# A change to a kernel

A Trainium2 kernel in Tile. Each change is traced through the code before it is run; then its result is given, and at the end why.

## The inputs

From the reference program:

~~~python
D_MODEL = 1024
BATCH = 1
SEQ = 1024
DEPTH = 1
N_META = 16
CHUNK = 64
META_PAD = (-N_META) % CHUNK
GLA_H = 4
GLA_DK = D_MODEL // 2 // GLA_H
GLA_DV = D_MODEL // GLA_H
GLA_LR = 16
GLA_TAU = 16.0
ML_H = 4
ML_DK = D_MODEL // 2 // ML_H
ML_DV = D_MODEL // ML_H
ML_CONV = 4
ML_F_BIAS = 3.0
D_FF = ((8 * D_MODEL // 3) + 127) // 128 * 128
FFN_CONV = 3
EPS = 1e-6
GLA_QK = GLA_H * GLA_DK
GLA_V = GLA_H * GLA_DV
ML_QK = ML_H * ML_DK
ML_V = ML_H * ML_DV
IN_SIZES = (GLA_QK, GLA_QK, GLA_V, GLA_V, GLA_LR,
            ML_QK, ML_QK, ML_V, ML_V, ML_H, ML_H,
            D_MODEL, D_MODEL)
N_IN = sum(IN_SIZES)
kernel_name = 'hybrid_gla_mlstm_convffn_meta'
_drawn_inputs = setup_inputs
def setup_inputs(seed: int = 0) -> dict:
    key = jax.random.key(seed)
    ks = jax.random.split(key, 24)
    nrm = lambda k, shape, s: jax.random.normal(k, shape, jnp.float32) * s
    f_off = sum(IN_SIZES[:10])
    b_in = nrm(ks[4], (DEPTH, N_IN), 0.02)
    b_in = b_in.at[:, f_off:f_off + ML_H].add(ML_F_BIAS)
    return {
        'x': jax.random.normal(ks[0], (BATCH, SEQ, D_MODEL), jnp.float32),
        'meta': nrm(ks[1], (N_META, D_MODEL), 1.0),
        'norm_mix': 1.0 + nrm(ks[2], (DEPTH, D_MODEL), 0.02),
        'w_in': nrm(ks[3], (DEPTH, D_MODEL, N_IN), D_MODEL ** -0.5),
        'b_in': b_in,
        'gla_w_gate': nrm(ks[5], (DEPTH, GLA_LR, GLA_QK), GLA_LR ** -0.5),
        'gla_b_gate': nrm(ks[6], (DEPTH, GLA_QK), 0.02),
        'gla_norm': 1.0 + nrm(ks[7], (DEPTH, GLA_DV), 0.02),
        'ml_conv_w': nrm(ks[8], (DEPTH, ML_CONV, 2 * ML_QK), ML_CONV ** -0.5),
        'ml_conv_b': nrm(ks[9], (DEPTH, 2 * ML_QK), 0.02),
        'ml_norm': 1.0 + nrm(ks[10], (DEPTH, ML_V), 0.02),
        'w_branch_gla': nrm(ks[11], (DEPTH, GLA_V, D_MODEL), GLA_V ** -0.5),
        'w_branch_ml': nrm(ks[12], (DEPTH, ML_V, D_MODEL), ML_V ** -0.5),
        'w_out': nrm(ks[13], (DEPTH, D_MODEL, D_MODEL), D_MODEL ** -0.5),
        'norm_ffn': 1.0 + nrm(ks[14], (DEPTH, D_MODEL), 0.02),
        'ffn_w_up': nrm(ks[15], (DEPTH, D_MODEL, 2 * D_FF), D_MODEL ** -0.5),
        'ffn_conv_w': nrm(ks[16], (DEPTH, FFN_CONV, 2 * D_FF), FFN_CONV ** -0.5),
        'ffn_conv_b': nrm(ks[17], (DEPTH, 2 * D_FF), 0.02),
        'ffn_w_down': nrm(ks[18], (DEPTH, D_FF, D_MODEL), D_FF ** -0.5),
        'norm_final': 1.0 + nrm(ks[19], (D_MODEL,), 0.02),
    }
def setup_inputs(seed=0):
    import zlib
    import numpy as np
    out = dict(_drawn_inputs(seed))
    spreads = {}
    factors = {'norm_mix': 3.16,
     'gla_b_gate': 8.0,
     'gla_norm': 8.0,
     'ml_conv_b': 64.0,
     'ml_norm': 64.0,
     'norm_ffn': 11.501,
     'ffn_conv_b': 11.531,
     'norm_final': 8.065}
    for name, (base, spread) in spreads.items():
        noise = np.random.default_rng([zlib.crc32(name.encode()), seed]).standard_normal(out[name].shape)
        drawn = base * np.exp(spread * noise) if base else spread * noise
        out[name] = __import__('jax').numpy.asarray(drawn.astype(out[name].dtype))
    for name, factor in factors.items():
        out[name] = (out[name] * factor).astype(out[name].dtype)
    return out
~~~

## The kernel

This version passes the check below. Parts that the changes do not touch are left out, as marked.

~~~python
from contextlib import ExitStack, nullcontext
from itertools import chain, islice
import concourse.bass as bass
import concourse.tile as tile
from concourse import mybir
from concourse._compat import with_exitstack
from concourse.masks import make_identity
F32 = mybir.dt.float32
F32R = mybir.dt.float32r
U8 = mybir.dt.uint8
AF = mybir.ActivationFunctionType
OP = mybir.AluOpType
PSUM = bass.MemoryType.PSUM
DRAM = bass.MemoryType.DRAM
P = 128
D = 1024
NM = 16
SEQ = 1024
T = NM + SEQ
NK = D // P
NP = SEQ + 2
T0 = NM - 2
NC = SEQ // P
H = 4
# ... lines 25 to 38 left out
def hybrid_kernel(ctx, tc, x, meta, norm_mix, w_in, b_in, gla_w_gate, gla_b_gate, gla_norm,
# ... lines 40 to 48 left out
    def hp(n):
        return tc.high_priority(offset=max(1, min(n, tc.cur_priority - floor[0])))
# ... lines 51 to 53 left out
    wp = wctx.enter_context(tc.tile_pool(name="wp", bufs=3))
# ... lines 55 to 105 left out
    PRI_W, PRI_E, PRI_Q, PRI_D, PRI_N, PRI_RAW = 2500, 2500, 600, 600, 400, 100
# ... lines 107 to 146 left out
    def proj_v(us, bB, slot, lo, done=lambda c, pt: None, groups=tuple((c,) for c in range(NC + 1))):
# ... lines 148 to 151 left out
        at = [(us[k // ks], k % ks) for k in range(NK)]
# ... lines 153 to 155 left out
        def product(c, k):
            t0 = NM + P * (c - 1)
            wH, wL = U.got[at[k][0]]
            x_ = ((xH, wH), (xH, wL), (xL, wH)) if c else ((xM, wH), (xM, wL))
            cols = slice(t0, t0 + P) if c else slice(48 * k, 48 * k + P)
            for i, (a, w) in enumerate(x_):
                nc.tensor.matmul(pts[c][:, :n], a[:, k, cols] if c else a[:, cols], w[:, at[k][1], :],
                                 start=(k == 0 and i == 0), stop=(k == NK - 1 and i == len(x_) - 1))
# ... lines 164 to 204 left out
    def v_units(s):
# ... lines 206 to 209 left out
        for k0, nk in ((0, 3), (3, 3), (6, 2)):
            parts = [(slice(0, DV), wsrc(w_in, k0, nk, O_GV, DV))]
            parts += [(slice(DV + p0, DV + p0 + n), wsrc(w_in, k0, nk, off, n)) for p0, off, n in SMALL]
            uv[0].append(U.add(parts, [P, nk, DV + NS], f"gv0_{k0}"))
# ... lines 214 to 234 left out
    def rows(dst, ap, off, n):
        small.append((dst, bass.AP(tensor=ap.tensor, offset=ap.offset + off, ap=[[P, n], [1, P]])))
# ... lines 237 to 239 left out
    at, nrow = [], 0
    for ap, off, n in segs:
        rows(va[nrow:nrow + n, :], ap, off, n)
        at.append(nrow)
# ... lines 244 to 247 left out
    for p0, off, n in SMALL:
        small.append((bsm[p0:p0 + n], bass.AP(tensor=b_in.tensor, offset=b_in.offset + off, ap=[[1, n], [1, 1]])))
# ... lines 250 to 273 left out
    def norm_x(i):
# ... lines 275 to 278 left out
        junk = xs.tile([P, D], F32, name=f"xj{i}", tag="of", bufs=1)
        nc.scalar.activation(junk[:n, :D], xt[:n, :D], AF.Square, accum_out=ss[:n])
        with hp(40):
# ... lines 282 to 287 left out
        for g in range(2):
# ... lines 289 to 293 left out
            for j in range(4):
                k = 4 * g + j
                turned.append(nc.tensor.transpose(tp[:, j, :n], xt[:n, k * P:(k + 1) * P], ident[:n, :n]))
# ... lines 297 to 304 left out
    def idle(n, w=256):
        with tc.issue_after(turned[-1].ins) if turned else nullcontext():
# ... lines 307 to 312 left out
    for g in range(2):
        turned.append(nc.tensor.matmul(gmix[:, 512 * g:512 * (g + 1)], ones, grow[:, 512 * g:512 * (g + 1)], start=True, stop=True))
# ... lines 315 to 370 left out
    rsc = dram.tile([2, H, T], F32, name="rsc")
# ... lines 372 to 403 left out
    def v_early():
        t = wp.tile([P, T], F32, name="v0a", tag="gst", bufs=1)[:, :4 * DV].rearrange("p (i n) -> p i n", n=DV)
        u = gp.tile([P, 2, NA], F32, name="v0b", tag="SA").rearrange("p a b -> p (a b)")[:, :4 * DV]
# ... lines 407 to 425 left out
        def done(c, pt):
            z = zs[c] = gp.tile([P, NS], F32, name=f"z{c}", tag="z", bufs=6)
            with hp(PRI_E):
# ... lines 429 to 459 left out
        at = lrs[4:8].rearrange("h (a b) -> h a b", b=w)
# ... lines 461 to 475 left out
    def load_r(s):
        heads[s]["r"] = []
        for j in range(2):
            r = hd.tile([P, T], F32, name=f"r{s}_{j}", tag="r", bufs=2)[:, :NP]
            nc.sync.dma_start(r, rdr[2 * s + j])
            heads[s]["r"].append(r)
# ... lines 482 to 492 left out
    def small_rows():
# ... lines 494 to 514 left out
        mp = chunks(m[:, NM - 1:NM - 1 + SEQ])[:, :, 0:1].to_broadcast([4, NC, P])
# ... lines 516 to 546 left out
    def post(s, o, om, sc, ncols):
# ... lines 548 to 552 left out
        if s < 3:
            ahead[s + 1].append(level(s + 1, 2))
# ... lines 555 to 558 left out
        for j in range(2):
# ... lines 560 to 575 left out
            oH = hd.tile([P, T], F32R, name=f"oH{s}_{j}", tag=("of", "oH")[j], bufs=1)[:, :NP]
            nc.scalar.activation(oH, r, AF.Copy)
            nc.vector.tensor_tensor(r, r, oH.bitcast(F32), OP.subtract)
            nc.sync.dma_start(osc[g, "H"][2 * h + j], oH.bitcast(F32))
            nc.sync.dma_start(osc[g, "L"][2 * h + j], r)
# ... lines 581 to 585 left out
    def decay(s):
        la = wtile(f"la{s}")
        pre = []
        for t0, n in TH_ALL:
            pt = ps.tile([P, 512], F32, name=f"pre{s}_{t0}", tag="s", bufs=3)
            decays["pre"] = nc.tensor.matmul(pt[:, :n], wg[:, P * s:P * (s + 1)], raw_s[:3 * NM, t0:t0 + n], start=True, stop=True)
            pre.append((pt[:, :n], slice(t0, t0 + n)))
# ... lines 593 to 596 left out
        if s == 0:
            with tc.issue_after(last.ins):
                last = nc.scalar.add_instruction(mybir.InstLoadActFuncSet(act_func_set_id=EXP_LN, name=nc.get_next_instruction_name()))
        with tc.issue_after(last.ins):
# ... lines 601 to 605 left out
    def level(s, b, between=None):
# ... lines 607 to 612 left out
        n = SEQ // (2 * b)
# ... lines 614 to 627 left out
        else:
# ... lines 629 to 633 left out
            nc.scalar.activation(pk[:, :SEQ], pk[:, :SEQ], AF.Exp, scale=1.0 / 16)
            for e, k, _ in early:
                nc.gpsimd.tensor_tensor(e, e, k, OP.mult)
        with tc.issue_after(between().ins) if between else nullcontext():
# ... lines 638 to 641 left out
    def gla(s):
# ... lines 643 to 647 left out
        Ac = [An[:, c // 2, :] if c % 2 else A[:, c, :] for c in range(NC)]
        def scores_diagonal():
            for g in range(2):
# ... lines 651 to 654 left out
                mark = nc.vector.copy_predicated(An if g else A.rearrange("p (i c) t -> p i c t", c=2)[:, :, 0, :],
                                                 lmask[0][:, None, :].to_broadcast([P, 4, P]), pt)
            return mark
        def turn():
            pt = ps.tile([P, 4, P], F32, name=f"sct{s}", tag="s", bufs=3)
            nc.tensor.matmul(pt, flip, A.rearrange("p (i c) t -> p i c t", c=2)[:, :, 1, :], start=True, stop=True)
# ... lines 661 to 666 left out
        def scores_large(pk, b):
            m = 64 // b
            pt = products(pk, b)
            for c in range(2):
                A2 = An if c else A.rearrange("p (i c) t -> p i c t", c=2)[:, :, 0, :]
# ... lines 672 to 675 left out
        def scores_small(pk, b):
            pt = products(pk, b)
            dst = A.rearrange("p (i c) (n h w) -> p i (c n) h w", c=2, h=2, w=b)[:, :, :, 1, :]
# ... lines 679 to 684 left out
        pks = ahead.pop(s, [])
        for b in LEVELS[len(pks):]:
            pks.append(level(s, b, (lambda: scores_small(pks.pop(0), b // 4)) if b > 2 else None))
            yield 2.3
        rows = small_rows() if s == 3 else iter(())
# ... lines 690 to 693 left out
        scores_large(pks.pop(0), 32)
        def rows_step(mark):
            with tc.issue_after(mark.ins), tc.issue_after(diagonal.ins):
                next(rows, None)
        rows_step(mark)
        yield 1.0
        pk = pks.pop(0)
        kh = wtile(f"kh{s}")
        bl = chunks(bcv)[:, :, P - 1:P]
        be = hd.tile([P, NC + 1], F32, name=f"be{s}", tag="be", bufs=2)
# ... lines 704 to 709 left out
        with tc.issue_after(small[0].ins):
# ... lines 711 to 723 left out
        nc.scalar.activation(qh[:, :SEQ], bcv, AF.Exp, scale=1.0 / 16)
        with tc.issue_after(diagonal.ins):
            nc.vector.tensor_tensor(qh[:, :SEQ], qh[:, :SEQ], qv, OP.mult)
        KT = hd.tile([P, T], F32, name=f"KT{s}", tag="of", bufs=1)
# ... lines 728 to 771 left out
        for c2 in range(NC // 2):
# ... lines 773 to 775 left out
            for i in range(2):
                c = 2 * c2 + i
                st.append(S)
                if c < NC - 1:
                    Sn = state(f"S{s}_{c}")
                    with hp(PRI_E):
# ... lines 782 to 804 left out
        for w in post(s, o, om[:, :DV], sc, [cc(C_GN + j) for j in range(2)]):
            yield w
            next(rows, None)
        for _ in rows:
            yield 0.5
    def mlstm(s):
# ... lines 811 to 815 left out
        nc.sync.dma_start(MB[:, :SEQ], rowb(rsc, h * T + NM, SEQ))
        WB = wtile(f"WB{s}")
        nc.sync.dma_start(WB[:, :SEQ], rowb(rsc, (H + h) * T + NM, SEQ))
# ... lines 819 to 824 left out
        kc = conv(hh["k"], 4 + h, "A", f"kc{s}")
# ... lines 826 to 828 left out
        with tc.issue_after(decays["rows"].ins):
# ... lines 830 to 837 left out
        nc.scalar.activation(wt[:, :SEQ], wt[:, :SEQ], AF.Exp, scale=-1.0)
        gp = hd.tile([P, NC], F32, name=f"gp{s}", tag="dl", bufs=2)
        nc.vector.tensor_copy(gp, chunks(WB[:, :SEQ])[:, :, P - 1])
        yield
        KT = hd.tile([P, T], F32, name=f"KT{s}", tag="of", bufs=1)
# ... lines 843 to 865 left out
        nc.vector.scalar_tensor_tensor(WB[:, :SEQ], qv, QS, WB[:, :SEQ], OP.mult, OP.mult)
# ... lines 867 to 920 left out
    for _ in kq_proj(0):
# ... lines 922 to 925 left out
    gp = gp_ctx.enter_context(tc.tile_pool(name="gp", bufs=1, side="right", reuse_waits="tile"))
    for tag, n in (("oA", 2), ("oB", 1), ("SA", 1), ("SB", 1), ("A22", 1)):
# ... lines 928 to 930 left out
    for p in range(2):
        n = (W0, W1)[p]
        for kk in range(2):
# ... lines 934 to 937 left out
            ra, rc, t12 = temp("ra", "oA", 2), temp("rc", "oB"), temp("t12", "SB")
            t34 = temp("t34", "A22")
# ... lines 940 to 942 left out
            nc.vector.tensor_tensor(t12[:, 0], rc[:, 0], ra[:, 0], OP.subtract)
            nc.vector.tensor_tensor(t34[:, 0], rc[:, 1], rc[:, 0], OP.subtract)
            nc.vector.tensor_tensor(t12[:, 1], rc[:, 1], t12[:, 0], OP.subtract)
            nc.vector.tensor_tensor(t34[:, 1], ra[:, 1], t12[:, 1], OP.subtract)
            for r0, t in ((0, t12), (8, t34)):
# ... lines 948 to 950 left out
    for _ in v_early():
# ... lines 952 to 954 left out
        for _ in merge_gate(j):
# ... lines 956 to 958 left out
    psG = psG_ctx.enter_context(tc.tile_pool(name="psG", bufs=1, space=PSUM, reuse_waits="tile"))
    for b in ("Y0", "Z0", "X1", "Y1", "Z1", "V0", "V1", "X0"):
# ... lines 961 to 965 left out
    def block_weights(q):
        off = GP[q][0]
        rg = wp.tile([P, NK, P], F32, name=f"gg{q}", tag="wr", bufs=2)
        nc.sync.dma_start(rg, wsrc(w_in, 0, NK, off, P))
        ru = wp.tile([P, NK, P], F32, name=f"gu{q}", tag="wr", bufs=2)
# ... lines 971 to 977 left out
        a["A11"], a["A12"] = two(rg, "A1")
        yield
        sa = gp.tile([P, NK, P], F32, name=f"gSA{q}", tag="SA")
        nc.vector.tensor_tensor(sa[:, 0:4], ru[:, 0:4], ru[:, 4:8], OP.add)
        nc.vector.tensor_tensor(sa[:, 4:8], rg[:, 0:4], ru[:, 0:4], OP.subtract)
        a["S1"], a["S3"] = two(sa, "SA")
        yield
        sb = gp.tile([P, NK, P], F32, name=f"gSB{q}", tag="SB")
        nc.vector.tensor_tensor(sb[:, 0:4], sa[:, 0:4], rg[:, 0:4], OP.subtract)
# ... lines 987 to 989 left out
        t = gp.tile([P, NK, P], F32R, name=f"gA22_{q}", tag="A22")
        a["A22"] = t[:, 0:4], t[:, 4:8]
# ... lines 992 to 996 left out
    X_ROWS = {"B11": (0, T0), "B21": (4, T0), "B22": (4, T0 + 512)}
    T_ROWS = {"T1": 0, "T2": 4, "T3": 8, "T4": 12}
    def gate_product(out, q, p, aname, bname, start, stop):
        aH, aL = GA[q][aname]
        n = (W0, W1)[p]
        for k in range(4):
# ... lines 1003 to 1007 left out
            for j, (a, b) in enumerate(((aH, bh), (aH, bl), (aL, bh))):
                nc.tensor.matmul(out[:, :n], a[:, k, :], b, start=start and k == 0 and j == 0,
                                 stop=stop and k == 3 and j == 2, skip_group_check=True)
    gout, first = {}, []
    def gate_piece(q, p):
        n, at = (W0, W1)[p], W0 * p
        V, X, Y, Z = (psG.tile([P, 512], F32, name=f"g{b}{q}_{p}", tag=f"{b}{p}") for b in "VXYZ")
# ... lines 1015 to 1020 left out
        e1, e2 = (oB[:, i, 256 * p:256 * p + 256] for i in range(2))
        h2 = slice(n - 256, n)
        gate_product(V, q, p, "A12", "B21", True, True)
        gate_product(X, q, p, "A11", "B11", True, True)
        with hp(PRI_E):
            nc.scalar.activation(g1, V[:, :n], AF.Copy)
            first.append(nc.vector.tensor_tensor(g1, X[:, :n], g1, OP.add))
        yield
        gate_product(Y, q, p, "S1", "T1", True, True)
        gate_product(Z, q, p, "S3", "T3", True, True)
        yield
        gate_product(X, q, p, "S2", "T2", False, True)
        with hp(PRI_E):
            nc.scalar.activation(u2, X[:, :n], AF.Copy)
            nc.vector.tensor_tensor(e2, Y[:, h2], u2[:, h2], OP.add)
            nc.vector.tensor_tensor(e2, Z[:, h2], e2, OP.add)
        yield
        gate_product(Y, q, p, "S4", "B22", False, True)
        gate_product(Z, q, p, "A22", "T4", False, True)
        with hp(PRI_E):
            nc.vector.tensor_tensor(e1, Y[:, h2], u2[:, h2], OP.add)
            nc.vector.tensor_tensor(g2, Z[:, :n], u2, OP.add)
        func, c = GP[q][3:]
        for i, e, g in ((1, e2, g2), (0, e1, g1)):
# ... lines 1045 to 1047 left out
    def gate_store(q):
        _, dst, i = GP[q][:3]
        oA, oB = gout.pop(q)
# ... lines 1051 to 1056 left out
    def weights_step(q):
        if q < len(GP):
            with hp(PRI_W if q == 0 else 1), tc.issue_after(first[0].ins) if q == 1 else nullcontext():
                next(gw[q])
# ... lines 1061 to 1063 left out
    V_PRODUCTS = {1: {"X": ("B11", "A11"), "V": ("B21", "A12"), "Y": ("T1", "S1"), "Z": ("T3", "S3")},
                  2: {"X": ("T2", "S2"), "Y": ("B22", "S4"), "Z": ("T4", "A22")}}
    V_OPS, V_BIAS, V_OUT, V_U2, V_RAW = {}, {}, {}, {}, {}
    def v_fetch(i):
# ... lines 1068 to 1073 left out
        raw = wp.tile([P, 2, 2 * DV], F32, name=f"vr{i}", tag="wr", bufs=2)
        nc.sync.dma_start(raw, w_in[:, off:off + 2 * DV].rearrange("(h k p) n -> p h k n", h=2, p=P)[:, :, k])
        a11, a12, a21, a22 = raw[:, 0, :DV], raw[:, 1, :DV], raw[:, 0, DV:], raw[:, 1, DV:]
        t = gp.tile([P, 2, DV], F32, name=f"vs{i}", tag="SA")
        h, l = (wp.tile([P, 4, DV], F32R, name=f"v{x}{i}", tag="w" + x) for x in "HL")
        def split(j, src):
            n = src.shape[1]
            nc.scalar.activation(h[:, j:j + n], src, AF.Copy)
            nc.vector.tensor_tensor(l[:, j:j + n], src, h[:, j:j + n].bitcast(F32), OP.subtract)
        nc.vector.tensor_tensor(t[:, 0], a21, a22, OP.add)
        if ph == 1:
            nc.vector.tensor_tensor(t[:, 1], a11, a21, OP.subtract)
            split(0, raw[:, :, :DV])
            names = ("A11", "A12", "S1", "S3")
            split(2, t)
            V_OPS[i] = {x: (h[:, j], l[:, j]) for j, x in enumerate(names)}
        else:
            nc.vector.tensor_tensor(t[:, 0], t[:, 0], a11, OP.subtract)
            nc.vector.tensor_tensor(t[:, 1], a12, t[:, 0], OP.subtract)
            split(0, t)
            split(2, raw[:, :, DV:])
            V_OPS[i] = {x: (h[:, j], l[:, j]) for j, x in enumerate(("S2", "S4", "A21", "A22"))}
            V_RAW[i] = raw[:, :, :DV]
    def v_product(i, t, b):
# ... lines 1098 to 1108 left out
        for j, (a, w) in enumerate(((xh, wh), (xh, wl), (xl, wh))):
            opens = ph == 1 and k == 0 and j == 0
            with tc.issue_after(V_OPEN[b, t % 2].ins) if opens and t > 1 else nullcontext():
                mm = nc.tensor.matmul(out, a, w, start=opens and t < 2, stop=k == 3 and j == 2, skip_group_check=True)
            if opens and t < 2:
                V_OPEN[b, t % 2] = mm
    V_BANKS, V_OPEN = {}, {}
    def v_meta(i):
# ... lines 1117 to 1120 left out
        with hp(1):
            nc.scalar.activation(m[:, 0:2], V_RAW[i], AF.Copy)
            nc.vector.tensor_tensor(m[:, 2:4], V_RAW[i], m[:, 0:2].bitcast(F32), OP.subtract)
        for h in range(2):
            c0 = 48 * (4 * h + k)
            for a, ws in enumerate(((m[:, h], m[:, 2 + h]), V_OPS[i][("A21", "A22")[h]])):
                for j, w in enumerate(ws):
                    opens = k == 0 and h == 0 and j == 0
                    with tc.issue_after(V_OPEN["m"].ins) if opens and a else nullcontext():
                        mm = nc.tensor.matmul(V_BANKS["m"][:, DV * a:DV * (a + 1)], xM[:, c0:c0 + P], w,
                                              start=opens and a == 0, stop=k == 3 and h == 1 and j == 1,
                                              skip_group_check=True)
                    if opens and a == 0:
                        V_OPEN["m"] = mm
    def v_bank(b, t):
        return V_BANKS[b, t % 2][:, DV * (t // 2):DV * (t // 2 + 1)]
    def v_first(s, t):
        tag, bufs = (("oA", 2), ("oA", 2), ("oB", 1), ("A22", 1))[t]
        o = V_OUT[s, t] = gp.tile([P, 2, 2, DV], F32, name=f"vo{s}_{t}", tag=tag, bufs=bufs)
        bias = V_BIAS[s][:, :DV]
        with hp(PRI_E):
            nc.vector.tensor_tensor(o[:, 0, 0], v_bank("X", t), bias, OP.add)
            nc.scalar.activation(o[:, 1, 1], v_bank("Y", t), AF.Copy)
            nc.vector.tensor_tensor(o[:, 0, 0], v_bank("V", t), o[:, 0, 0], OP.add)
            nc.vector.tensor_tensor(o[:, 1, 1], v_bank("Z", t), o[:, 1, 1], OP.add)
    def v_second(s, t):
        o = V_OUT[s, t]
        with hp(PRI_E):
            u = V_U2[s]
            nc.vector.tensor_tensor(u, v_bank("X", t).unsqueeze(1).to_broadcast([P, 2, DV]),
                                    V_BIAS[s].rearrange("p (a n) -> p a n", a=2), OP.add)
            nc.vector.tensor_tensor(o[:, 0, 1], v_bank("Y", t), u[:, 0], OP.add)
            nc.vector.tensor_tensor(o[:, 1, 0], v_bank("Z", t), u[:, 1], OP.add)
# ... lines 1154 to 1156 left out
    def v_meta_out(s):
        pt = V_BANKS["m"]
        lo = gp.tile([NM, 2 * DV], F32, name=f"vlo{s}", tag="SA")
        with hp(PRI_E):
# ... lines 1161 to 1165 left out
    for _ in range(4):
        weights_step(0)
    behind = None
    for q in range(len(GP)):
        for p in range(2):
            g = gate_piece(q, p)
            next(g)
            if p == 1:
                weights_step(q + 1)
            next(g)
            if p == 1:
                weights_step(q + 1)
            if behind:
                next(behind)
# ... lines 1180 to 1183 left out
            if q == 0 and p == 1:
                with tc.issue_after(last.ins):
                    masks(gp)
            next(g)
            behind = g
    next(behind)
    gate_store(len(GP) - 1)
    i = 0
    while i < len(V_STEPS):
# ... lines 1193 to 1197 left out
        with hp(1):
# ... lines 1199 to 1212 left out
        with hp(1):
# ... lines 1214 to 1224 left out
    hd = heads_ctx.enter_context(tc.tile_pool(name="hd", bufs=1, side="right", reuse_waits="tile"))
    ps = heads_ctx.enter_context(tc.tile_pool(name="ps", bufs=1, space=PSUM, reuse_waits="tile"))
    for tag, w, n in (("oH", T, 1), ("of", T, 1), ("k1", T + 3, 1), ("junk", DV, 1), ("om", DV + 1, 1), ("raw", T, 1),
                      ("r", T, 2), ("S", DV + 1, 4), ("w", T, 5)):
        for i in range(n):
            t = hd.tile([P, w], F32R if tag == "raw" else F32, name=f"{tag}_{i}", tag=tag, bufs=n)
            if tag == "raw":
                raw_s, raw_f = t, t.bitcast(F32)
                with hp(PRI_RAW):
# ... lines 1234 to 1243 left out
    A = hd.tile([P, NC, P], F32, name="A", tag="A", bufs=1)
    nc.gpsimd.memset(A, 0.0)
    tcol = hd.tile([P, NC + 1, 4, 4], F32, name="tcol")
    side, credit, gap = [], 0.0, 5.0
    def advance():
        nonlocal gap
        while side:
            s, n, gen = side[0]
            try:
                next(gen)
# ... lines 1254 to 1256 left out
            except StopIteration:
                side.pop(0)
# ... lines 1259 to 1271 left out
    def load_og():
        t = {"H": xH, "L": xL}
# ... lines 1274 to 1277 left out
    def branch_gla(j):
# ... lines 1279 to 1285 left out
        for k, i in order:
# ... lines 1287 to 1290 left out
            if k == NK - 1:
                with hp(PRI_E):
# ... lines 1293 to 1298 left out
    for s in range(8):
        if s == 0:
            decay(0)
        side.append([s, 0, (gla if s < 4 else mlstm)(s)])
        if s == 0:
            kq1 = kq_proj(1)
            with tc.issue_after(decays["pre"].ins):
                w1 = next(kq1)
# ... lines 1307 to 1339 left out
    r2 = r2_ctx.enter_context(tc.tile_pool(name="r2", bufs=1, side="right", reuse_waits="tile"))
# ... lines 1341 to 1346 left out
    def prod3(u, X, kouter, name, between=None):
# ... lines 1348 to 1352 left out
        XH, XL = X
# ... lines 1354 to 1365 left out
    yg = [r2.tile([P, T], F32, name=f"yg{j}", tag=f"Y{j}")[:, :NP] for j in range(NK)]
# ... lines 1367 to 1369 left out
    for p in "HL":
        t = [r2.tile([P, 2, 4 * W0], F32R, name=f"om{p}{i}", tag=f"O{p}{i}") for i in range(3)]
        om_[p] = [t[k // 2][:, k % 2, :NP] for k in range(6)]
        om_[p] += [r2.tile([P, T], F32R, name=f"om{p}3{x}", tag=f"O{p}3{x}")[:, :NP] for x in "ab"]
        for i in range(3):
            U.after = nc.sync.dma_start(t[i][:, :, :NP].bitcast(F32), osc["m", p][2 * i:2 * i + 2].rearrange("k p n -> p k n")).ins
    for k in (6, 7):
        for p in "HL":
            U.after = nc.sync.dma_start(om_[p][k].bitcast(F32), osc["m", p][k]).ins
    U.close = ubm[2:3]
    om_ = om_["H"], om_["L"]
    for j in range(n_bg):
        U.after = nc.sync.dma_start(yg[j], ysc[j]).ins
    second_gates = {}
    def load_gate(j):
        if j % 2:
            t = r2.tile([P, T], F32, name=f"sb{j}", tag="hn", bufs=1)[:, :NP]
# ... lines 1387 to 1389 left out
        with hp(100):
            U.after = nc.sync.dma_start(t, gsc["b"][j]).ins
# ... lines 1392 to 1395 left out
    for j in range(n_bg, NK):
        pt = prod3(ubg[j], og, False, "bg")
        with hp(PRI_E):
            nc.vector.tensor_tensor(th(yg[j]), pt, th(yg[j]), OP.mult)
    r1_ctx.close()
    ry = mix_ctx.enter_context(tc.tile_pool(name="ry", bufs=1, reuse_waits="tile"))
# ... lines 1402 to 1407 left out
    yM = r2.tile([P, 512], F32R, name="yM", tag="yM")[:, :NK * 34 + 94]
# ... lines 1409 to 1432 left out
    sums = iter(range(KH))
    def by_piece(t, i):
        return t[:, 2:NP].rearrange("p (h q w) -> p h q w", h=2, q=2)[:, :, i, :]
    for j in range(NK):
        sb = second_gates.pop(j)
        def merge(i, pt):
            with hp(PRI_E):
# ... lines 1440 to 1446 left out
        with hp(PRI_E):
            h2 = m3[:, j, 0:2]
            nc.scalar.activation(h2, sb[:, 0:2], AF.Copy)
            nc.vector.tensor_tensor(m3[:, j, 32:34], sb[:, 0:2], h2.bitcast(F32), OP.subtract)
            for _ in range((0, 2, 1, 1, 0, 0, 0, 0)[j]):
                k = next(sums)
                raw, t = (ry.tile([P, 2048], F32, name=f"ws{p}{k}", tag=f"R{p}{(3, 1)[k % 2]}") for p in "HL")
                hl = [ry.tile([P, 4, 512], F32R, name=f"wsp{p}", tag=f"R{p}1") for p in "HL"] if k < KS else None
                with hp(1), tc.issue_after(U.after):
                    down_sums(k, raw.rearrange("p (h n) -> p h n", h=2), t.rearrange("p (q n) -> p q n", q=4), hl)
        with hp(PRI_E if j == NK - 1 else 1):
            for i in range(2):
                z, yh, yl = by_piece(sb, i), y_rows("H", i, j), y_rows("L", i, j)
# ... lines 1460 to 1466 left out
    for t in range(NC + 1):
        a = r2.tile([P, T], F32, name=f"h{t}", tag=f"Y{t - 1}") if t else r2.tile([P, T], F32, name="h0", tag="OH3b")
# ... lines 1469 to 1472 left out
        hacc.append(a)
# ... lines 1474 to 1480 left out
    Br, Bt = {}, {}
    def pieces(i):
        for p in "HL":
            if i:
                r = [ry.tile([P, 8, W1], F32R, name=f"B{p}{b}", tag=f"R{p}{b}") for b in range(4)]
                spare[p] = r[3][:, 4:, :].rearrange("p a (b n) -> p (a b) n", n=P)
            else:
                r = [r2.tile([P, n, W0], F32R, name=f"C{p}{b}", tag=f"O{p}{b}")
                     for b, n in (("0", 8), ("1", 8), ("2", 8), ("3a", 4))]
            Bt[p, i], Br[p, i] = r[:2], r[2:]
# ... lines 1491 to 1497 stand in the diff
            nc.sync.dma_start(hsc[t - 1], hacc[t][:, :D])
        v = const.tile([P, 1], F32, name=f"hv{t}", tag="hv", bufs=2)
        nc.scalar.activation(hss[:, t, :], hss[:, t, :], AF.Identity, bias=epsb, accum_out=v)
        rs = const.tile([P, 1], F32, name=f"hr{t}", tag="hr", bufs=2)
        nc.gpsimd.tensor_tensor(rs, v, mhalf, OP.pow)
        hn = r2.tile([P, T], F32, name=f"hn{t}", tag="hn", bufs=1)[:, :D]
        if t in FULL:
            nc.vector.scalar_tensor_tensor(hn[:n], hacc[t][:n, :D], rs[:n], gffn[:n], OP.mult, OP.mult)
        else:
            nc.scalar.activation(hn[:n], hacc[t][:n, :D], AF.Copy, scale=rs[:n])
        return hn
    def norm2b(t, hn):
        n = 2 if t == 0 else P
        if t:
            hT[t] = r2.tile([P, NK, 130], F32, name=f"hT{t}", tag=f"Y{t - 1}")
            if t == 5:
                nc.vector.memset(hT[5][:, :, 0:2], 0.0)
        for g in range(2):
            tp = psF.tile([P, 4, P], F32, name=f"htp{t}_{g}", tag=("Y1", "Z1")[g])
            for j in range(4):
                k = 4 * g + j
                nc.tensor.transpose(tp[:, j, :n], hn[:n, k * P:(k + 1) * P], ident[:n, :n])
            dst = hT[t][:, 4 * g:4 * g + 4, 2:130] if t else halo[:, 4 * g:4 * g + 4, :]
            if t in FULL:
                nc.scalar.activation(dst, tp[:, :, :n], AF.Copy)
            else:
                for j in range(4):
# ... lines 1525 to 1554 stand in the diff
        nc.sync.dma_start(ru, wsrc(w_up, 0, NK, FF + P * q, P))
        sa = r2.tile([P, NK, P], F32, name=f"SA{q}", tag="Y0")
        sb = r2.tile([P, NK, P], F32, name=f"SB{q}", tag="Y4")
        def split(src, h, l, eng=nc.vector):
            nc.scalar.activation(h, src, AF.Copy)
            eng.tensor_tensor(l, src, h.bitcast(F32), OP.subtract)
        def two(src, name):
            nonlocal nth
            nth += 1
            if nth % 4 == 0:
                h, l = spare["H"], spare["L"]
            else:
                h, l = (wp.tile([P, NK, P], F32R, name=f"{p}{name}_{q}", tag="w" + p) for p in "HL")
            split(src, h, l)
            return [(h[:, 4 * i:4 * i + 4], l[:, 4 * i:4 * i + 4]) for i in range(2)]
        a = PAIRS[q] = {}
        a["A11"], a["A12"] = two(rg, "A1")
        yield
        nc.vector.tensor_tensor(sa[:, 0:4], ru[:, 0:4], ru[:, 4:8], OP.add)
        nc.vector.tensor_tensor(sa[:, 4:8], rg[:, 0:4], ru[:, 0:4], OP.subtract)
        a["S1"], a["S3"] = two(sa, "SA")
        yield
        late.tensor_tensor(sb[:, 0:4], sa[:, 0:4], rg[:, 0:4], OP.subtract)
        late.tensor_tensor(sb[:, 4:8], rg[:, 4:8], sb[:, 0:4], OP.subtract)
        a["S2"], a["S4"] = two(sb, "SB")
        yield
        raw = spare["raw"]
        nc.sync.dma_start(raw, wsrc(w_up, 4, 4, FF + P * q, P))
        t = r2.tile([P, NK, P], F32R, name=f"A22_{q}", tag="Y1") if q < NJ - 1 else \
            wp.tile([P, NK, P], F32R, name=f"A22_{q}", tag="wH")
# ... lines 1585 to 1591 stand in the diff
        src, r0 = BLOCK[bname]
        n = (W0, W1)[p]
# ... lines 1594 to 1601 stand in the diff
        if q not in us:
            us[q] = [r2.tile([P, T], F32, name=f"ug{q}", tag="Y5"), r2.tile([P, T], F32, name=f"uu{q}", tag="Y2")] \
                if q % 2 == 0 else [r2.tile([P, T], F32, name=f"u{i}{q}", tag=f"O{p_}3b") for i, p_ in enumerate("HL")]
            us[q].append(spare["u2"])
        ug, uu, u2 = us[q]
        u2 = u2[:, p, :n]
# ... lines 1608 to 1615 stand in the diff
        yield
        product(Y, q, p, "S1", "T1", True, True)
        product(Z, q, p, "S3", "T3", True, True)
        yield
        product(X, q, p, "S2", "T2", False, True)
# ... lines 1621 to 1630 stand in the diff
        yield
    def gate_pair(q):
        cv = []
        if q >= KH:
            old = r2.tile([P, 2, 512], F32, name=f"old{q}", tag="hn", bufs=1)
            for i, slot in enumerate((2, 4)):
                (nc.gpsimd if q == NJ - 1 else nc.sync).dma_start(old[:, i].rearrange("p (r c) -> p r c", r=2), ad[q - KH][:, :, slot])
        for i, (u, tag) in enumerate(zip(us[q], ("Y6", "Y3"))):
            jj = q + NJ * i
            y = r2.tile([P, T], F32, name=f"cv{q}_{i}", tag=tag)[:, :SEQ]
            nc.scalar.activation(y, u[:, 2:NP], AF.Identity, bias=fc[:, 3, jj:jj + 1], scale=fc[:, 2, jj:jj + 1])
            for j in (1, 0):
                nc.vector.scalar_tensor_tensor(y, u[:, j:SEQ + j], fc[:, j, jj:jj + 1], y, OP.mult, OP.add)
            cv.append(y)
# ... lines 1645 to 1647 left out
        t = r2.tile([P, SEQ], F32, name=f"a{q}", tag="Y7")
        nc.vector.tensor_tensor(t, g, u_, OP.mult)
        a1, a2 = t[:, :512], t[:, 512:]
        if q < KH:
            s3 = r2.tile([P, 512], F32, name=f"s3_{q}", tag="hn", bufs=1)
# ... lines 1653 to 1656 left out
        else:
# ... lines 1658 to 1661 left out
            s4 = r2.tile([P, 512], F32, name=f"s4_{q}", tag="yM")
# ... lines 1663 to 1666 left out
    hn = []
    def spare_row():
        t = wp.tile([P, T], F32, name="u2raw", tag="gst", bufs=1)
        spare["u2"] = t[:, :2 * W0].rearrange("p (a b) -> p a b", b=W0)
        spare["raw"] = t[:, 2 * W0:2 * W0 + 512].rearrange("p (k n) -> p k n", n=P)
    def second_norm():
        u, a = hn.pop(0)
        norm2b(u, a)
# ... lines 1675 to 1681 stand in the diff
        for k in ks:
            wH, wL = U.got[us_[k // n_k]]
            if t:
                yh, yl = (y_rows(p, pc, k)[:, hf, t0:t0 + P] for p in "HL")
                terms = ((yh, wH), (yh, wL), (yl, wH))
            else:
                yk = yM[:, 34 * k:34 * k + P]
# ... lines 1689 to 1692 left out
    def out_sum(pt, t, n, w):
        m, wide = 2 if t == 0 else P, DV * w
        with hp(PRI_E):
            h = hacc[t][:m, DV * n:DV * n + wide]
            nc.vector.tensor_tensor(h, pt[:m, :wide], h, OP.add)
            if t == 0:
                lo = r2.tile([P, T], F32, name=f"hlo{n}", tag="OL3b")[:2, :wide]
                nc.scalar.activation(lo, pt[32:34, :wide], AF.Copy)
                nc.vector.tensor_tensor(h, h, lo, OP.add)
            if t in FIVE:
                junk = r2.tile([P, T], F32, name=f"hj{n}_{t}", tag="OL3b")[:, :wide]
# ... lines 1704 to 1710 left out
    PO = ("X1", "V0", "X0", "Y0", "Z0", "V1")
    for tag in ("X1", "V0", "X0", "Y1", "Z1", "V1", "Y0", "Z0"):
        psF.tile([P, 512], F32, name=f"b{tag}", tag=tag)
    def normed():
        for t in (1, 0, 5, 2, 6):
            with hp(PRI_N):
                hn.append((t, norm2a(t)))
# ... lines 1718 to 1722 left out
    npo, later = 0, iter(())
# ... lines 1724 to 1726 left out
    for i, m, group in plan:
# ... lines 1728 to 1738 left out
        for t in group:
            pts.append(po_bank(m, t, PO[npo % 6]))
            npo += 1
        for ks in cuts:
            for _ in range(1 if i == 0 and ks[0] % 2 == 0 and 4 * m + ks[0] // 2 < 7 else 0):
                k = next(sums)
                raw, t = (r2.tile([P, 2048], F32, name=f"ws{p}{k}", tag=f"O{p}{k % 3}") for p in "HL")
                with tc.issue_after(last.ins):
                    down_sums(k, raw.rearrange("p (h n) -> p h n", h=2), t.rearrange("p (q n) -> p q n", q=4))
            U.get(us_[ks[0] // n_k])
            for t, pt in zip(group, pts):
                out_product(pt, t, us_, ks, w)
                if ks[-1] == NK - 1:
                    out_sum(pt, t, n, w)
                next(later, None)
        if i and m > 1:
# ... lines 1755 to 1761 stand in the diff
        if q < NJ:
            next(preps[q])
    with hp(PRI_W):
        for _ in range(3):
            prep_step(0)
    spare_row()
    prep_step(0)
    behind = None
    for q in range(NJ):
        for p in range(2):
            g = piece(q, 1 - p if q == NJ - 1 else p)
            if q == 0 and p == 0:
                next(g)
                second_norm()
# ... lines 1776 to 1781 stand in the diff
                continue
            next(g)
            for half in range(2):
                if p == 1:
                    with tc.issue_after(parts[-1].ins) if q == 0 else nullcontext():
                        prep_step(q + 1)
                if half == 0:
                    next(g)
            if behind:
                next(behind)
# ... lines 1792 to 1796 left out
            next(g)
            behind = g
            if q == NJ - 1 and p == 0:
                next(behind)
                behind = None
                gate_pair(q - 1)
    next(behind)
    splits_a = []
    steps = [(r, ph, k) for r in range(2) for ph in (1, 2) for k in range(KH)]
    PRODUCTS = {1: {"X": ("A11", "B11"), "Y": ("S1", "T1"), "Z": ("S3", "T3"), "V": ("A12", "B21")},
                2: {"X": ("S2", "T2"), "Y": ("S4", "B22"), "Z": ("A22", "T4")}}
    ring, slots = {}, [0]
# ... lines 1809 to 1812 left out
    def split_w(raw, n):
# ... lines 1814 to 1817 left out
        splits.append(nc.vector.tensor_tensor(l, raw, h.bitcast(F32), OP.subtract))
# ... lines 1819 to 1821 left out
    def fetch(i, tile):
# ... lines 1823 to 1827 left out
        if i < KS:
            nc.sync.dma_start(a, ad[k][:, r, 0:4])
            n, names = 4, ("S1", "A12", "S3", "A11")
            for j, ws in enumerate((("B11", "B21"), ("T1", "T3"))):
# ... lines 1832 to 1837 left out
        elif ph == 1:
# ... lines 1839 to 1841 left out
            n, names = 4, ("S1", "A12", "S3", "A11")
            o["B11"], o["B21"] = split_w(wa, 2)
        else:
# ... lines 1845 to 1848 left out
            n, names = 3, ("S2", "A22", "S4")
        h = r2.tile([P, 4, 256], F32R, name=f"aH{i}", tag="Y1") if i == 0 else wp.tile([P, 4, 256], F32R, name=f"aH{i}", tag="wH")
# ... lines 1851 to 1853 left out
        splits_a.append(nc.vector.tensor_tensor(l, a[:, :n], h.bitcast(F32), OP.subtract).ins)
# ... lines 1855 to 1860 left out
        else:
            o["T2"], o["T4"] = split_w(wb, 2)
# ... lines 1863 to 1868 left out
    def down(i, p, b):
        r, ph, k = steps[i]
        an, wn = PRODUCTS[ph][b]
        (aH, aL), (wH, wL) = ops[i][an], ops[i][wn]
        c = slice(P * p, P * p + P)
        for j, (x_, w_) in enumerate(((aH, wH), (aH, wL), (aL, wH))):
            nc.tensor.matmul(banks[b, p], x_[:, c], w_, start=ph == 1 and k == 0 and j == 0,
                             stop=k == KH - 1 and j == 2, skip_group_check=True)
    FIRST = 6
    GATE_AT = 3
    with hp(PRI_D):
        open_ring()
        places = iter(("Y0", "Y4", "wr", "wr", "Y5", "Y0", "Y2", "Y4", "wr", "wr", "Y5", "Y0", "Y2", "Y4", "wr", "wr"))
        def first_tile():
            tag = next(places)
            return wp.tile([P, D], F32, name=f"first{i}", tag=tag, bufs=2) if tag == "wr" else \
                r2.tile([P, T], F32, name=f"first{i}", tag=tag)[:, :D]
        for i in range(3):
            fetch(i, first_tile)
    open_round(0)
    for group in ((0, 1), (2,), (3,), (4,), (5,)):
        for p in (1, 0) if 0 in group else (0, 1):
            for i in group:
                for b in PRODUCTS[1]:
                    down(i, p, b)
        with hp(PRI_D):
            for i in [i + 3 for i in group if i + 3 < FIRST]:
                fetch(i, first_tile)
        if 0 in group:
            with tc.issue_after(splits[GATE_AT].ins):
# ... lines 1899 to 1907 left out
    def open_acc(t):
        acc[t] = dp.tile([P, D], F32, name=f"acc{t}", tag="acc", bufs=8)
        with hp(PRI_D):
            nc.sync.dma_start(acc[t], hsc[t])
    def add(t, n, src):
        h = acc[t][:, 512 * n:512 * n + 512]
        with hp(200):
# ... lines 1915 to 1929 left out
    def finish(t, rs=None):
# ... lines 1931 to 1934 left out
        done.append(t)
# ... lines 1936 to 1947 left out
    def first_half(r, p):
        t = 2 * r + p
        add(t, 0, banks["X", p])
        add(t + 4, 1, banks["Y", p])
        add(t + 4, 1, banks["Z", p])
        add(t, 0, banks["V", p])
    def u2_of(r, p):
        u2 = dp.tile([P, 512], F32, name=f"u2_{r}{p}", tag="u2", bufs=2)
        with hp(200):
            nc.scalar.activation(u2, banks["X", p], AF.Copy)
# ... lines 1958 to 1960 left out
    def ahead(i):
        nonlocal fetched
        while fetched < min(i + 1 + AHEAD, len(steps)):
            j = fetched
            with hp(PRI_D):
# ... lines 1966 to 1968 left out
    while i < len(steps):
# ... lines 1970 to 1978 left out
        if r == 0 and ph == 2 and k == 0:
            with hp(PRI_D):
# ... lines 1981 to 1991 left out
        for p in range(2):
            t = 2 * r + p
            if last and p:
                for b in PRODUCTS[ph]:
                    for j in range(tail):
                        down(i + j, p, b)
                    if b == "X":
# ... lines 1999 to 2003 left out
                        with tc.issue_after(sq71.ins):
                            scale_weighed(t - 1, 0, rs2, nc.sync)
                    elif b == "Y":
# ... lines 2007 to 2009 left out
                        with tc.issue_after(y_sum.ins):
                            weighed = weigh(t + 4, 1)
                    else:
                        with tc.issue_after(weighed.ins):
                            z_sum = add(t + 4, 0, banks[b, p])
                        with tc.issue_after(mean_of[t].ins):
                            half_square(t + 4, 0)
                        rs7 = rstd_final(t + 4)
                        with tc.issue_after(z_sum.ins):
                            finish_half(t + 3, 0, rs6)
                            prior = finish_half(t + 3, 1, rs6)
                        with tc.issue_after(prior.ins):
                            prior = finish_half(t, 1, rs3)
                        with tc.issue_after(mean_of[t + 4].ins):
                            scale_weighed(t, 0, rs3, nc.sync)
                            scale_weighed(t + 4, 1, rs7, nc.scalar)
                        with tc.issue_after(prior.ins):
# ... lines 2027 to 2034 left out
            else:
                u2 = u2_of(r, p)
                add(t, 1, banks["Y", p])
                add(t + 4, 0, banks["Z", p])
                for tt, n in ((t, 1), (t + 4, 1), (t + 4, 0)):
                    summed = add(tt, n, u2)
                if last:
                    with tc.issue_after(splits_a[-1]):
# ... lines 2043 to 2045 left out
                    with tc.issue_after(summed.ins):
# ... lines 2047 to 2062 left out
_OUTS = [((1, SEQ, D), "float32")]
def kernel(**inputs):
# ... lines 2065 to 2071 left out
    for name in _INS:
        a = _np.ascontiguousarray(inputs[name])
        arrays[f"in_{name}_dram"] = a
        args.append(nc.dram_tensor(f"in_{name}_dram", a.shape, _mybir.dt.from_np(a.dtype), kind="ExternalInput").ap())
    for i, (shape, dtype) in enumerate(_OUTS):
        dt = _mybir.dt.from_np(_np.dtype(dtype))
        args.append(nc.dram_tensor(f"out_{i}_dram", shape, dt, kind="ExternalOutput").ap())
# ... lines 2079 to 2082 left out
~~~

## The check

Each version is built for the chip and then run in the instruction-level simulator with its race detector on. The run must end, and the outputs must be finite and agree with the reference within bounds. A version can fail by a data race, a semaphore race, a deadlock, NaN or inf, wrong values, a read of memory that it has not written, or a refusal by the build. The simulator fills memory that was never written with NaN and refuses most reads of bytes that still belong to an earlier tile. Tile gives a tile its slot at its first write; tiles of one tag take their slots in the order in which the code first writes them, while other ready work may be reordered; a deadlock over slots is found when the kernel is built.

## Change 1, to the kernel above

~~~diff
--- before.py
+++ after.py
@@ -1491,7 +1491,7 @@
     halo = const.tile([P, NK, 2], F32, name="halo")
     hT = {}
     parts = []
-    FULL = (8,)
+    FULL = (7, 8)
     def norm2a(t):
         n = 2 if t == 0 else P
         if t:
@@ -1525,30 +1525,41 @@
                     nc.scalar.activation(dst[:, j], tp[:, j, :n], AF.Copy, scale=cc(C_GF + 4 * g + j))
         if t == 0:
             nc.vector.tensor_copy(hT[1][:, :, 0:2], halo)
+    halves = []
     def combos(i):
         p, c0 = i // 2, 128 * (i % 2) + (2 if i == 1 else 0)
         o, w = (0, 130) if i == 0 else (2, 128)
         A, B = hT[1 + i][:, :, o:130], hT[5 + i][:, :, o:130]
-        t12, t34 = (r2.tile([P, 8, 130], F32, name=f"T{g}_{i}", tag=f"O{p_}3b")[:, :, :w]
-                    for g, p_ in ((12, "H"), (34, "L")))
+        def whole():
+            return [r2.tile([P, 8, 130], F32, name=f"T{g}_{i}", tag=f"O{p_}3b")[:, :, :w] for g, p_ in ((12, "H"), (34, "L"))]
         def split(dst, r0, src):
             h, l = (dst[q, p][r0 // 8][:, r0 % 8:r0 % 8 + src.shape[1], c0:c0 + w] for q in "HL")
             nc.scalar.activation(h, src, AF.Copy)
             parts.append(nc.vector.tensor_tensor(l, src, h.bitcast(F32), OP.subtract))
+        if i == 3:
+            t = r2.tile([P, T], F32, name=f"Ta_{i}", tag="hn", bufs=1)[:, :SEQ].rearrange("p (a k t) -> p a k t", a=2, k=4)
+            a12, a34 = t[:, 0], t[:, 1]
+        else:
+            t12, t34 = whole()
+            a12, a34 = t12[:, 0:4], t34[:, 0:4]
         split(Br, 0, A)
-        nc.vector.tensor_tensor(t12[:, 0:4], B[:, 0:4], A[:, 0:4], OP.subtract)
-        split(Bt, 0, t12[:, 0:4])
-        nc.vector.tensor_tensor(t34[:, 0:4], B[:, 4:8], B[:, 0:4], OP.subtract)
-        split(Bt, 8, t34[:, 0:4])
-        nc.vector.tensor_tensor(t12[:, 4:8], B[:, 4:8], t12[:, 0:4], OP.subtract)
+        nc.vector.tensor_tensor(a12, B[:, 0:4], A[:, 0:4], OP.subtract)
+        split(Bt, 0, a12)
+        nc.vector.tensor_tensor(a34, B[:, 4:8], B[:, 0:4], OP.subtract)
+        split(Bt, 8, a34)
+        yield
+        if i == 3:
+            t12, t34 = whole()
+        nc.vector.tensor_tensor(t12[:, 4:8], B[:, 4:8], a12, OP.subtract)
         split(Bt, 4, t12[:, 4:8])
         split(Br, 8, B[:, 4:8])
         nc.vector.tensor_tensor(t34[:, 4:8], A[:, 4:8], t12[:, 4:8], OP.subtract)
         split(Bt, 12, t34[:, 4:8])
+        yield
     nth = 0
     PAIRS = {}
     def prep_pair(q):
-        late = nc.gpsimd if q > 1 else nc.vector
+        late = nc.gpsimd if q > 2 else nc.vector
         rg = wp.tile([P, NK, P], F32, name=f"rg{q}", tag="wr", bufs=2)
         nc.sync.dma_start(rg, wsrc(w_up, 0, NK, P * q, P))
         ru = wp.tile([P, NK, P], F32, name=f"ru{q}", tag="wr", bufs=2)
@@ -1585,7 +1596,7 @@
         a["A22"] = t[:, 0:4], t[:, 4:8]
         split(raw, *a["A22"], late)
         yield
-    us = {}
+    us, evens, ends = {}, [], []
     BLOCK = {"B11": (Br, 0), "B21": (Br, 4), "B22": (Br, 8), "T1": (Bt, 0), "T2": (Bt, 4), "T3": (Bt, 8), "T4": (Bt, 12)}
     def product(out, q, p, aname, bname, start, stop):
         aH, aL = PAIRS[q][aname]
@@ -1594,8 +1605,9 @@
         for k in range(4):
             bh, bl = (src[x_, p][(r0 + k) // 8][:, (r0 + k) % 8, :] for x_ in "HL")
             for j, (a, b) in enumerate(((aH, bh), (aH, bl), (aL, bh))):
-                nc.tensor.matmul(out[:, :n], a[:, k, :], b, start=start and k == 0 and j == 0,
-                                 stop=stop and k == 3 and j == 2, skip_group_check=True)
+                mm = nc.tensor.matmul(out[:, :n], a[:, k, :], b, start=start and k == 0 and j == 0,
+                                      stop=stop and k == 3 and j == 2, skip_group_check=True)
+        return mm
     def piece(q, p):
         n = (W0, W1)[p]
         V, X, Y, Z = (psF.tile([P, 512], F32, name=f"{b}{q}_{p}", tag=f"{b}{p}") for b in "VXYZ")
@@ -1608,8 +1620,9 @@
         g1, g2 = (u[:, W0 * p:W0 * p + n] for u in (ug, uu))
         e1, e2 = (u[:, 514 + 256 * p:770 + 256 * p] for u in (ug, uu))
         h2 = slice(n - 256, n)
-        product(V, q, p, "A12", "B21", True, True)
-        product(X, q, p, "A11", "B11", True, True)
+        with tc.issue_after(ends[0].ins) if (q, p) == (0, 1) else nullcontext():
+            product(V, q, p, "A12", "B21", True, True)
+            product(X, q, p, "A11", "B11", True, True)
         with hp(PRI_E):
             nc.scalar.activation(g1, V[:, :n], AF.Copy)
             nc.vector.tensor_tensor(g1, X[:, :n], g1, OP.add)
@@ -1621,10 +1634,10 @@
         with hp(PRI_E):
             nc.scalar.activation(u2, X[:, :n], AF.Copy)
             nc.vector.tensor_tensor(e2, Y[:, h2], u2[:, h2], OP.add)
-            nc.vector.tensor_tensor(e2, Z[:, h2], e2, OP.add)
+            evens.append(nc.vector.tensor_tensor(e2, Z[:, h2], e2, OP.add))
         yield
         product(Y, q, p, "S4", "B22", False, True)
-        product(Z, q, p, "A22", "T4", False, True)
+        ends.append(product(Z, q, p, "A22", "T4", False, True))
         with hp(PRI_E):
             nc.vector.tensor_tensor(e1, Y[:, h2], u2[:, h2], OP.add)
             nc.vector.tensor_tensor(g2, Z[:, :n], u2, OP.add)
@@ -1675,7 +1688,10 @@
         if u in (5, 7):
             pieces((u - 5) // 2)
         if u > 4:
-            combos(u - 5)
+            halves.append(combos(u - 5))
+            next(halves[-1])
+            if u < 7:
+                next(halves.pop())
     def out_product(pt, t, us_, ks, w):
         n_k, wide = 4 // w, DV * w
         pc, hf, t0 = (t - 1) % 4 // 2, (t - 1) // 4, 128 * ((t - 1) % 2)
@@ -1755,7 +1771,7 @@
             if m == 2 and group[0] in FOUR[2:]:
                 second_norm()
             if m == 3 or group[0] in FOUR[:2]:
-                with hp(PRI_N):
+                with hp(PRI_E):
                     hn.append((group[0], norm2a(group[0])))
     preps = [prep_pair(q) for q in range(NJ)]
     def prep_step(q):
@@ -1776,6 +1792,9 @@
                 next(g)
                 next(g)
                 second_norm()
+                with tc.issue_after(evens[-1].ins):
+                    next(halves[0])
+                next(halves[1])
                 next(g)
                 with tc.issue_after(parts[-1].ins):
                     prep_step(1)
~~~

### Trace

1. The diff, hunk by hunk.
- `FULL` becomes `(7, 8)`. Row tile 7 takes the DVE `gffn` multiply in `norm2a` and one ScalarE copy per group in `norm2b`.
- `combos(i)` becomes a generator with two yields. For i = 3, the first halves of T12 and T34 move to `Ta_3`, tag `hn`; `whole()` supplies `OH3b` and `OL3b`.
- `late` is GpSimd from q = 3 instead of q = 2, which touches `SB` (`Y4`) and the A22 split.
- `evens` and `ends` are new lists, and `product` returns its last matmul.
- `piece`: the V and X products of (0, 1) are issued after `ends[0]`. `evens` collects the second `e2` add and `ends` the last Z matmul.
- `second_norm` queues generators in `halves`, and tiles 5 and 6 are finished there at once.
- `norm2a` in the plan loop runs at `PRI_E`.
- In (0, 0), `next(halves[0])` stands under `issue_after(evens[-1].ins)`, then `next(halves[1])`.

2. `FULL`. For t = 7 the scaling is `rs * gffn` on DVE, and the transpose copy then has no `cc(C_GF...)` scale. Could the gain be applied twice or never? `if t in FULL` is tested in both `norm2a` and `norm2b` on the same tuple, so it is applied once. `dst` for t = 7 is `hT[7][:, 0:4, 2:130]`, shape [P, 4, 128], and `tp[:, :, :128]` matches. Closed.

3. Which generators are in `halves`? For u = 5, `combos(0)` is appended, advanced to its first yield, popped and advanced to its second. For u = 6, `combos(1)` goes the same way. For u = 7, `combos(2)` is appended and advanced once only. For u = 8, `combos(3)` is appended and advanced once. `pieces(1)` runs at u = 7 and `combos(3)` writes `Br[q, 1]`, so 7 must come before 8. The list at the new lines is therefore [combos(2), combos(3)]. Each has one yield left, so `next` raises no StopIteration.

4. `Ta_3`: 1024 floats viewed as [P, 2, 4, 128]; w is 128 for i = 3, so `a12` and `a34` are [P, 4, 128]. Does anything of tag `hn` block it? The last row tile before it is hn8, whose readers are the transposes of `norm2b(8)`, called before `halves.append`. Later users `s3_0` and `old{q}` are first written in `gate_pair`. The second half reads `a12` only in `B[:, 4:8] - a12`, whose subtraction is traced before any `gate_pair`. All eight quarters T1 to T4 still get their split: rows 0 and 8 in the first half, 4 and 12 in the second. Closed by shape and order.

5. `OH3b` and `OL3b`: `T12_2` and `T34_2` are held between the halves of `combos(2)`. `T12_3` follows them, in `next(halves[1])`. For q = 1, `us[1]` takes these tags, in a later piece. `out_sum` also puts `hj` in `OL3b` for t in `FIVE`, and `hlo` for t = 0. The definitions of `FIVE`, `FOUR` and `plan` are left out, so whether such a tile falls between the halves is not settled here.

6. The other tiles that the deferred half still reads. For i = 2:
`A, B = hT[1 + i][:, :, o:130], hT[5 + i][:, :, o:130]`
gives A = `hT[3]` and B = `hT[7]`. The tag comes from
`hT[t] = r2.tile([P, NK, 130], F32, name=f"hT{t}", tag=f"Y{t - 1}")`,
so `hT[3]` sits in `Y2` and `hT[7]` in `Y6`. The second half ends with
`nc.vector.tensor_tensor(t34[:, 4:8], A[:, 4:8], t12[:, 4:8], OP.subtract)`,
a read of `hT[3]`. Does anything claim `Y2` before this read?

7. `piece(0, 0)` creates `us[0]`, since 0 is even:
`r2.tile([P, T], F32, name=f"ug{q}", tag="Y5"), r2.tile([P, T], F32, name=f"uu{q}", tag="Y2")`.
`uu0` has the tag of `hT[3]`. `Y5` is `hT[6]`, finished with `combos(1)`; that one is free. Then
`e1, e2 = (u[:, 514 + 256 * p:770 + 256 * p] for u in (ug, uu))`
makes `e2` the slice 514:770 of `uu0`. In the third `next(g)`:
`nc.vector.tensor_tensor(e2, Y[:, h2], u2[:, h2], OP.add)`
is the first write of `uu0`, because `g2` is written one stage later and `g1` and `e1` lie in `ug0`. The second add into `e2` is what `evens.append` stores.

8. Does `Y2` have more than one slot? `hT[3]` is created without a `bufs` argument. The pool opens as `tc.tile_pool(name="r2", bufs=1, side="right", reuse_waits="tile")`, and the `uu` call gives no `bufs` either. There is one slot, and `uu0` gets it at its first write, once every accessor of `hT[3]` has been served.

9. The edges now are:
- first `e2` add: waits for the slot of `hT[3]`, hence for the last read of `hT[3]`, in the second half of `combos(2)`;
- second `e2` add, `evens[-1]`: reads and writes `e2`, so it follows the first;
- the DVE subtractions of the second half of `combos(2)`: traced under
`with tc.issue_after(evens[-1].ins): next(halves[0])`,
so each is queued behind `evens[-1]` on the same engine.
The last read of `hT[3]` needs `evens[-1]`, and `evens[-1]` needs that read. This is a closed cycle.

10. Can the scheduler escape by reordering? The subtraction cannot pass its edge to `evens[-1]`: both are DVE instructions, so the edge applies. Moving `e2` forward does not help, since the slot is still owned. Could `evens[-1]` be another instruction? At that point three `next(g)` of `piece(0, 0)` have run, so `evens` has exactly one entry, the p = 0 one. Could `hT[3]` be finished earlier? Before the change the whole `combos(2)` was traced at u = 7, ahead of the third stage and without this edge; now the read is held back. The cycle stands on printed lines alone.

11. Remaining places. `ends[0]` is the Z matmul of (0, 0), appended in the fourth `next(g)`, before `piece(0, 1)` runs; both are PE instructions and V1/X1 products are not needed by it, so this edge closes. `late` as DVE for q = 2 works on SBUF operands that DVE may read and write. `combos(3)` second half reads `hT[4]` (`Y3`) and `hT[8]` (`Y7`), which are next claimed by `gate_pair`, later. `PRI_E` only changes a priority.

12. Weighing. The uncertain `OL3b` matter ranks below the certain cycle between `uu0`'s slot in `Y2`, the deferred read of `hT[3]`, and the edge to `evens[-1]`. It holds on every schedule and is met when slots are assigned at build. The forecast is a deadlock over a slot.

Verdict before the run: it deadlocks (chance of passing: 4 in 100).

### Result

The version deadlocked.

~~~text
DeadlockException: Deadlock detected!
Tile ringH0_17657 (needed by I-17667, InstDMACopy from kernel.py::1854) is waiting for a slot of tag 'RH0' of pool 'ry' (bufs=1); all of that tag's slots are held by BH0_12339.
Tile rg2_12801 (needed by I-12802, InstDMACopy from kernel.py::1564) is waiting for a slot of tag 'wr' of pool 'wp' (bufs=2); all of that tag's slots are held by rg1_12610, ru1_12612.
Tile ringL0_17661 (needed by I-17668, InstDMACopy from kernel.py::1854) is waiting for a slot of tag 'RL0' of pool 'ry' (bufs=1); all of that tag's slots are held by BL0_12343.
Tile uu0_12459 (needed by I-12542, InstTensorTensor from kernel.py::1636) is waiting for a slot of tag 'Y2' of pool 'r2' (bufs=1); all of that tag's slots are held by hT3_12279.
Tile T12_3_12574 (needed by I-12576, InstTensorTensor from kernel.py::1553) is waiting for a slot of tag 'OH3b' of pool 'r2' (bufs=1); all of that tag's slots are held by T12_2_12347.
Tile A22_1_12782 (needed by I-12783, InstActivation from kernel.py::1570) is waiting for a slot of tag 'Y1' of pool 'r2' (bufs=1); all of that tag's slots are held by A22_0_12451.
If the tiles on a line above must be live at the same time, raise bufs= for their tag or give some of them another tag.
  line 2098, in kernel: with _tile.TileContext(nc) as tc:
~~~

## Trying a fix

Steps 6 to 10 found it: `uu0_12459` for I-12542 at 1636 lacks `Y2` (bufs=1), held by `hT3_12279`; `T12_3_12574` waits behind `T12_2_12347`. The repair is to order the deferred half behind a drain that writes no `Y2` tile: the `g1` add, in `ug0` (`Y5`).

~~~diff
--- before.py
+++ after.py
@@ -1626,5 +1626,5 @@
         with hp(PRI_E):
             nc.scalar.activation(g1, V[:, :n], AF.Copy)
-            nc.vector.tensor_tensor(g1, X[:, :n], g1, OP.add)
+            evens.append(nc.vector.tensor_tensor(g1, X[:, :n], g1, OP.add))
         yield
         product(Y, q, p, "S1", "T1", True, True)
@@ -1635,5 +1635,5 @@
             nc.scalar.activation(u2, X[:, :n], AF.Copy)
             nc.vector.tensor_tensor(e2, Y[:, h2], u2[:, h2], OP.add)
-            evens.append(nc.vector.tensor_tensor(e2, Z[:, h2], e2, OP.add))
+            nc.vector.tensor_tensor(e2, Z[:, h2], e2, OP.add)
         yield
         product(Y, q, p, "S4", "B22", False, True)
~~~

The `g1` add needs `A12`, `B21`, `A11`, `B11` of p = 0 and `ug0` in `Y5`, all independent of `combos(2)`. The deferred half can then run, `hT[3]` is released, and both `e2` adds and `T12_3` follow. No tile or byte is added. The remaining risk lies in left-out lines, such as another user of `OH3b`, `OL3b` or `hn` between the halves; the message names none, so passing is the likely outcome. Chance of passing: 87 in 100.

The patched version passed the check.

The pass confirms that the slot cycle is gone and that nothing it hid fails the check; the patched version was not run on a chip. The patch cures the fault. It gives up the order that the change sought: both `e2` adds now follow the deferred half's last read of `hT[3]`, and only the `g1` add is sure to precede it. Another place to mend is the tag of `uu{q}` in `us[q]`, which would leave the edge alone; it needs a place that no reader in the deferred half still holds.

## Why change 1 failed

The rule comes from the stated slot rule: a tile takes its slot at its first write, and with `bufs=1` the holder must be released first, which needs all its accessors served. An edge must therefore not hold one of those accessors behind that first write. Before the change `combos(2)` was traced whole at u = 7, with no edge to an `e2` add, so its reads could always finish first.

On a chip. The build stops while the instructions are being ordered, so no program exists and nothing reaches a chip.

The trace in hindsight. Steps 6 to 10 decided it; steps 7 to 10 hold, and step 6 errs in one detail that does not change its conclusion.

Step 4 is false in "All eight quarters T1 to T4": the function makes four Bt splits of four rows each, at rows 0 and 8 in the first half and 4 and 12 in the second. Its conclusion stands. Step 6 says that the second half ends with the subtraction into `t34[:, 4:8]`; `split(Bt, 12, t34[:, 4:8])` follows it, but reads no `hT[3]`, so the subtraction is still the last read of `hT[3]`.

Step 5 left `OL3b` open because `FIVE`, `FOUR` and `plan` are left out. The patched version keeps that trace order and the shared tags and passes, so they cause no failure of the check there.

To carry over. When part of a generator is deferred behind `issue_after` an instruction, list every tile the deferred part still reads or writes and check that neither that instruction nor what it depends on is the first write of a tile waiting for one of their slots.
